# A change to a kernel

A Trainium2 kernel in raw Bass. Each change is traced through the code before it is run; then its result is given, and at the end why.

## The inputs

From the reference program:

~~~python
D_MODEL = 1024
BATCH = 1
SEQ = 256
DEPTH = 1
DEC_BATCH = 8
DEC_SEQ = 4
PAST_LEN = 1024
PAGE_SIZE = 128
NSA_HEADS = 8
NSA_KV_HEADS = 2
NSA_HEAD_DIM = 64
NSA_GROUP = NSA_HEADS // NSA_KV_HEADS
CMP_STRIDE = 16
CMP_BLOCK = 2 * CMP_STRIDE
CMP_HIDDEN = 256
SLC_BLOCK = 64
SLC_TOPK = 16
WINDOW = 512
NSA_QBLOCK = 64
SEL_FORCED = 1.0e4
ROPE_THETA = 10000.0
NSA_Q_W = NSA_HEADS * NSA_HEAD_DIM
NSA_KV_W = NSA_KV_HEADS * NSA_HEAD_DIM
HG_HEADS = 4
HG_DK = 128
HG_DV = 128
HG_CHUNK = 64
HG_W = HG_HEADS * HG_DK
HG_VW = HG_HEADS * HG_DV
N_EXPERTS = 32
TOP_K = 4
D_FF = D_MODEL
SWIGLU_LIMIT = 7.0
SWIGLU_ALPHA = 1.702
MOE_BLOCK = 256
LN_EPS = 1e-5
RMS_EPS = 1e-6
DN_ALPHA = (2 * DEPTH) ** 0.25
DN_BETA = (8 * DEPTH) ** -0.25
SPLITS = (NSA_Q_W, 6 * NSA_KV_W, 3 * NSA_HEADS, HG_W, HG_W, HG_VW, HG_VW, D_MODEL, D_MODEL)
D_IN = sum(SPLITS)
kernel_name = "nsa_hgrn2_gated_merge_moe_decoder_step"
~~~

The reference program's inputs, by name, type and shape:

~~~text
x_prompt: float32 [1, 256, 1024]
x_sample: float32 [8, 4, 1024]
cache_cmp_kv: float32 [1, 80, 128, 2, 2, 64]
cache_slc_kv: float32 [1, 80, 128, 2, 2, 64]
cache_win_kv: float32 [1, 8, 512, 2, 2, 64]
state_hgrn: float32 [1, 8, 4, 128, 128]
page_table: int32 [8, 8]
w_in: float32 [1, 1024, 5400]
pe_ck: float32 [1, 32, 64]
w_ck1: float32 [1, 2048, 256]
w_ck2: float32 [1, 256, 64]
pe_cv: float32 [1, 32, 64]
w_cv1: float32 [1, 2048, 256]
w_cv2: float32 [1, 256, 64]
hg_lb_logits: float32 [2, 512]
hg_norm_w: float32 [1, 128]
w_pa: float32 [1, 512, 1024]
w_pb: float32 [1, 512, 1024]
w_o: float32 [1, 1024, 1024]
ln1_g: float32 [1, 1024]
ln1_b: float32 [1, 1024]
w_router: float32 [1, 1024, 32]
b_router: float32 [1, 32]
w_gu: float32 [1, 32, 1024, 2048]
b_gu: float32 [1, 32, 2048]
w_dn: float32 [1, 32, 1024, 1024]
b_dn: float32 [1, 32, 1024]
ln2_g: float32 [1, 1024]
ln2_b: float32 [1, 1024]
~~~

## The kernel

This version passes the check below. Parts that the changes do not touch are left out, as marked.

~~~python
import math
from contextlib import ExitStack
import numpy as np
import concourse.bass as bass
from concourse import mybir
F32 = mybir.dt.float32
I32 = mybir.dt.int32
ALU = mybir.AluOpType
ACT = mybir.ActivationFunctionType
AXX = mybir.AxisListType.X
P = 128
D = 1024
KD = D // P
# ... lines 14 to 37 left out
NE = 32
CAP = 64
DF = D
# ... lines 41 to 52 left out
LAST_BANKS = [6, 2, 0]
# ... lines 54 to 57 left out
def constant_parts():
    i = np.arange(P)
    parts = {}
    parts["ident"] = np.eye(P)
# ... lines 62 to 82 left out
    for lv in (0, 1, 2):
        whole = parts["ident"] if lv == 0 else parts[f"level{lv}"]
# ... lines 85 to 138 left out
NSLOT, PIECES = 8, 6
# ... lines 140 to 142 left out
        self.engine, self.semaphore, self.count, self.values = engine, semaphore, 0, {}
# ... lines 144 to 150 left out
        def step(instruction, n=1):
# ... lines 152 to 154 left out
def trunk_kernel(nc, ins, outs):
    with ExitStack() as ctx:
# ... lines 157 to 161 left out
        psum = [ctx.enter_context(nc.psum_tensor(f"bank{b}", [P, 512], F32)) for b in range(8)]
# ... lines 163 to 167 left out
        ident = C("ident")
# ... lines 169 to 178 left out
        x_rows = part(big, 20480, [3, D])
# ... lines 180 to 193 left out
        w_pa = part(big, 0, [HG, D])
        w_pb = part(big, 4096, [HH, D])
# ... lines 196 to 230 left out
        ln1 = part(const, CONST_N - 2 * D, [2, D])
        h_rows = part(work, 0, [3, D])
        y_rows = part(work, 3 * D, [3, D])
# ... lines 234 to 260 left out
        ring_gu, ring_dn = ring_views([2, 2 * DF]), ring_views([4, D])
# ... lines 262 to 283 left out
        ln2 = [part(big, D * n, [D]) for n in range(2)]
        ln2_q = [part(big, 2 * D + D // 4 * n, [D // 4]) for n in range(2)]
# ... lines 286 to 288 left out
        ye_last, pgT_last = part(gates, 0, [512]), part(xT, 0, [3, P])
        h_perm, y_sum = y_rows, h_rows
        xe = [[part(gates, 0, [4, P]), part(xT, 0, [4, P])],
              [part(work, 2 * D + D // 4, [4, P]), part(gates, 3968, [4, P])]]
        pgT = part(gates, 512, [3, P])
        g_lim, u_lim, sg, act_rows = (part(gates, 896 + 512 * n, [512]) for n in range(4))
        act_T = part(gates, 2944, [4, P])
        ye = part(gates, 3456, [512])
        pick_rows = part(small, 0, [3, 2, CAP])
        pg = part(work, 6 * D, [2, 3, 2, CAP])
# ... lines 299 to 335 left out
        piece_free = sem("piece_free")
# ... lines 337 to 340 left out
        gathered, pg_turned, xe_copied, pgT_copied = sem("gathered"), sem("pg_turned"), sem("xe_copied"), sem("pgT_copied")
        gu_done, g_ready, u_ready, sg_ready = sem("gu_done"), sem("g_ready"), sem("u_ready"), sem("sg_ready")
        ug_ready, act_ready = sem("ug_ready"), sem("act_ready")
        act_turned, act_copied, ye_copied = sem("act_turned"), sem("act_copied"), sem("ye_copied")
        comb_done, y_added = sem("comb_done"), sem("y_added")
# ... lines 346 to 363 left out
        forerun = {"pe": [(s_, 1) for s_ in (pg_turned, act_turned)] + [(piece_free, PIECES)],
# ... lines 365 to 399 left out
        def score(pe, s, part_):
# ... lines 401 to 405 left out
            for b4 in range(4):
                own = slice(b4 * 32, (b4 + 1) * 32)
                last = pe.matmul(psum[1 + part_][own, :], q_own[:, 1, own], kt_stage[(12 * s + 4 * part_ + b4) % 8],
                                 start=True, stop=True, skip_group_check=True)
# ... lines 410 to 423 left out
        def _(sp):
# ... lines 425 to 551 left out
            def load_group(group, expert_at, last=False):
                for n in range(2 * NSLOT + 1, 4 * PIECES if last else 4 * PIECES + 2 * NSLOT + 1):
                    e, j = n // PIECES, n % PIECES
                    sp.wait_ge(piece_free, group * (4 * PIECES) + (n - NSLOT + 1 + PIECES))
                    load_piece((n - 1) % NSLOT, expert_at(e), j)
            for n in range(NSLOT + 1, 2 * NSLOT + 1):
                sp.wait_ge(piece_free, n - NSLOT + PIECES)
                load_piece((n - 1) % NSLOT, n // PIECES, n % PIECES)
# ... lines 560 to 570 left out
            sp.wait_ge(piece_free, group * (4 * PIECES) + (2 * NSLOT + 2 + PIECES))
            for n, name in enumerate(("ln2_g", "ln2_b")):
                sp.dma_start(ln2[n], ins[name].partition_broadcast(P).rearrange("p a n -> p (a n)")).then_inc(params_loaded, 16)
                for c in range(4):
                    sp.dma_start(ln2_q[n][NS * c:NS * (c + 1), :],
                                 ins[name][:, c * D // 4:(c + 1) * D // 4].partition_broadcast(NS).rearrange("p a n -> p (a n)"))\
                      .then_inc(params_loaded, 16)
            def store_half(t, half):
                cols = slice(half * 512, (half + 1) * 512)
                sp.dma_start(outs["y_p"][0, t * P:(t + 1) * P, cols], y_sum[:, t, cols]).then_inc(y_stored, 16)
            sp.wait_ge(y_ready, 2)
            sp.dma_start(outs["y_p"][0, 0:P, :], y_sum[:, 0, :]).then_inc(y_stored, 16)
# ... lines 583 to 585 left out
            sp.dma_start(outs["y_s"].rearrange("b t (c n) -> c (b t) n", c=4), y_sum[:, 2, 0:D // 4]).then_inc(y_stored, 16)
# ... lines 587 to 590 left out
        def _(pe):
            pe.wait_ge(const_loaded, 16)
            for _ in range(14):
                pe.matmul(psum[7][:, 0:P], ident, ident, start=True, stop=True)
            pe.wait_ge(x_loaded, 32)
            for t in range(2):
                for h in range(2):
                    for k in range(4):
                        last = pe.transpose(psum[2 * t + h][:, k * P:(k + 1) * P],
                                            x_rows[:, t, (4 * h + k) * P:(4 * h + k + 1) * P], ident)
                    last.then_inc(x_turned, 1)
            for k in range(KD):
                last = pe.transpose(psum[4][:, k * NS:(k + 1) * NS], x_rows[0:NS, 2, k * P:(k + 1) * P], ident[0:NS, 0:NS])
# ... lines 604 to 613 left out
            def level_scores(n):
# ... lines 615 to 623 left out
                for t, (t0, m) in enumerate(TILES[:LEVEL_TILES[n]]):
                    for h in range(HH):
                        out = psum[5 + t][:, h * P:(h + 1) * P] if t < 2 else psum[7][NS * h:NS * (h + 1), 0:NS]
                        last = pe.matmul(out, k[:, h, t0:t0 + m], q[:, h, t0:t0 + m], start=True, stop=True, skip_group_check=(t == 2))
                last.then_inc(level_done, 1)
            first_block()
            for g, (kind, j, n) in enumerate(GROUPS):
# ... lines 631 to 641 left out
                elif kind == "kT":
                    pe.wait_ge(kv_ready, 1)
                    for t, (t0, m) in enumerate(TILES):
                        last = pe.transpose(bank[:, t0:t0 + m], kv[0:m, t, (2 + 2 * n) * GD:(3 + 2 * n) * GD], ident[0:m, 0:m])
                elif BLOCKS[j][3]:
                    for k in range(KD):
                        if kind == "q":
                            for g2 in range(G):
                                head = g2 * HG + n
                                last = pe.matmul(bank[g2 * DH:(g2 + 1) * DH, 0:NT], w[:, k, head * DH:(head + 1) * DH], xTv[:, k, :],
                                                 start=(k == 0), stop=(k == KD - 1), skip_group_check=True)
# ... lines 653 to 655 left out
                else:
                    t0, m = TILES[n]
                    cols = BLOCKS[j][2]
                    if n == 2:
                        for k in range(KD):
                            for c in range(4):
                                last = pe.matmul(bank[32 * c:32 * c + NS, 0:cols // 4], xTv[:, k, t0:t0 + m],
                                                 w[:, k, c * cols // 4:(c + 1) * cols // 4],
                                                 start=(k == 0), stop=(k == KD - 1), skip_group_check=True)
# ... lines 665 to 677 left out
            for v in range(2):
                last = pe.transpose(psum[3][:, v * LP:(v + 1) * LP], pe_rows[0:LP, v, :], ident[0:LP, 0:LP])
            last.then_inc(codes_done, 1)
            pe.wait_ge(pairs_loaded, 16)
            for l in range(2):
                bank_clear(pe, l)
                for v in range(2):
                    last = pe.transpose(psum[l][:, v * P:(v + 1) * P], pair_rows[:, l, v, :], ident)
# ... lines 686 to 688 left out
            def turn_pages(u, first, end):
                for n in range(first, end):
# ... lines 691 to 698 left out
                    for j in range(4):
                        last = pe.transpose(psum[turns % 3][:, j * P:(j + 1) * P], pages[at % 3][:, j, l, v, :], ident)
# ... lines 701 to 790 left out
            for t, (t0, m) in enumerate(TILES):
                for h in range(HH):
                    if t < 2:
                        last = pe.transpose(psum[t][:, h * DK:(h + 1) * DK], hkF[:, h, t0:t0 + m], ident)
                    else:
                        last = pe.matmul(psum[2][NS * h:NS * (h + 1), 0:DK], hkF[:, h, t0:t0 + m], ident, start=True, stop=True,
                                         skip_group_check=True)
                last.then_inc(khat_turned, 1)
            block_keys(5)
            for t in range(2):
                for h in range(HH):
                    pe.matmul(psum[5 + t][:, h * DK:(h + 1) * DK], attv[t][:, h, :], hi[:, t, h * DK:(h + 1) * DK],
                              start=(h == 0), stop=False, skip_group_check=True)
            pe.wait_ge(c_copied, C_COPIES[6])
            for h in range(HH):
                own = slice(NS * h, NS * (h + 1))
                pe.matmul(psum[7][own, 0:DK], attv[2][own, :], hi[own, 2, 0:DK], start=True, stop=False, skip_group_check=True)
            for c in range(SEQ // CH):
# ... lines 809 to 817 left out
                if c:
                    pe.wait_ge(state_step, HH * c)
                    for h in range(HH):
                        last = pe.matmul(psum[5 + c // 2][rows, h * DK:(h + 1) * DK], hqF[:, h, CH * c:CH * (c + 1)],
                                         Sp[:, (c - 1) % 2, h * DK:(h + 1) * DK], start=False, stop=(c % 2 == 1),
                                         skip_group_check=True)
# ... lines 824 to 826 left out
            for b in range(DB):
                for h in range(HH):
                    last = pe.matmul(psum[7][NS * h:NS * (h + 1), 0:DK], qe_own[:, h, NS * b:NS * (b + 1)], S0[:, b, h, :],
                                     start=False, stop=(b == DB - 1), skip_group_check=True)
            last.then_inc(o_done, 1)
            def turn_outputs():
                pe.wait_ge(pcs_step, 2)
                pe.wait_ge(fill_copied, 2)
                for t in range(3):
                    pe.wait_ge(o_ready, t + 1)
                    if t < 2:
                        for h in range(HH):
                            last = pe.transpose(psum[5 + t][:, h * P:(h + 1) * P], o_rows[:, t, h * DK:(h + 1) * DK], ident)
                    else:
                        last = pe.transpose(psum[7][:, 0:HH * NS], o_rows[:, 2, 0:DK], ident)
# ... lines 842 to 888 left out
            def prompt_turn(it):
# ... lines 890 to 892 left out
                for i, blk in enumerate(PT_BLOCKS[it]):
# ... lines 894 to 899 left out
                    for n in range(4):
                        if blk is None:
                            last = pe.transpose(out[0:NCP, n * P:(n + 1) * P], pcs[:, it // 2, 4 * (it % 2) + n, :], ident)
                        else:
                            br, kb = blk
                            last = pe.transpose(out[:, n * P:(n + 1) * P], probs[it % 2][:, n, br, kb * P:(kb + 1) * P], ident)
                    last.then_inc(pt_turned, 1)
            def prompt_values(it):
# ... lines 908 to 910 left out
                for i, blk in enumerate(PT_BLOCKS[it]):
                    for g in range(G):
# ... lines 913 to 917 left out
                        last = pe.matmul(psum[7][g * DH:(g + 1) * DH, 0:2 * P], v, probsT[0:keys, i, 2 * g * P:2 * (g + 1) * P],
                                         start=(i == 0), stop=(blk is None), skip_group_check=True)
# ... lines 920 to 944 left out
            for s in range(2):
# ... lines 946 to 951 left out
                for b4 in range(4):
                    own = slice(b4 * 32, (b4 + 1) * 32)
                    pe.matmul(psum[0][own, 0:NCS], q_own[:, 0, own], ckT[:, 4 * s + b4, :], start=True, stop=True,
                              skip_group_check=True)
# ... lines 956 to 959 left out
                for i in range(12):
# ... lines 961 to 978 left out
                    for j in range(4):
                        rows = slc_rows[s][:, b4, 4 * part_ + j, 0, :] if part_ < 2 else win_rows[s][:, b4, j, 0, :]
                        last = pe.transpose(psum[KEY_BANK[n % 3]][:, j * P:(j + 1) * P], rows, ident)
# ... lines 982 to 990 left out
                for q in range(4):
# ... lines 992 to 999 left out
                    if q < 3:
                        for j in range(4):
                            c0 = (4 * q + j) * P if q < 2 else 1056 + j * P
                            last = pe.transpose(bank[:, j * P:(j + 1) * P], s_rows[:, c0:c0 + P], ident)
                    else:
                        pe.transpose(bank[0:NS, 0:P], s_rows[:, PAST:PAST + NS], ident)
                        pe.transpose(bank[0:NS, P:2 * P], s_rows[:, 1568:1568 + NS], ident)
                        last = pe.transpose(bank[0:NCS, 2 * P:3 * P], s_rows[:, 1600:1600 + NCS], ident)
# ... lines 1008 to 1010 left out
                for j in range(13):
# ... lines 1012 to 1014 left out
                    for b4 in range(4):
# ... lines 1016 to 1021 left out
                        last = pe.matmul(psum[7][own, branch * P:(branch + 1) * P], p, keys, start=(j == 0), stop=(j == 12),
                                         skip_group_check=True)
                for n in range(2):
                    last = pe.matmul(psum[7][:, n * P:(n + 1) * P], s_T[0:NS, 3, n * P:(n + 1) * P],
                                     kv[0:NS, 2, (3 + 2 * n) * GD:(4 + 2 * n) * GD], start=False, stop=True, skip_group_check=True)
# ... lines 1027 to 1031 left out
                pe.transpose(psum[7][:, 3 * P:4 * P], so_rows, ident).then_inc(spv_done, 1)
# ... lines 1033 to 1046 left out
            for k in range(KD):
                pe.wait_ge(mix_ready, k + 1)
                for c in range(4):
                    last = pe.matmul(psum[4][NS * c:NS * (c + 1), 0:D // 4], mixT[:, k, SEQ:NT], w_o[c // 2][:, k, c % 2 * (D // 4):(c % 2 + 1) * (D // 4)],
                                     start=(k == 0), stop=(k == KD - 1), skip_group_check=True)
            last.then_inc(wo_done, 1)
            pe.wait_ge(x_again, 96)
            pe.transpose(psum[0][:, 0:2 * KD], gb_rows[0:2 * KD, :], ident[0:2 * KD, 0:2 * KD]).then_inc(route_sent, 1)
# ... lines 1055 to 1062 left out
            def turn_r(i):
# ... lines 1064 to 1068 left out
                for k in range(4):
                    last = pe.transpose(psum[2 + i % 2][:, k * m:(k + 1) * m],
                                        h_rows[0:m, LN_ORDER[at], (4 * n + k) * P:(4 * n + k + 1) * P], ident[0:m, 0:m])
# ... lines 1072 to 1080 left out
            def keep_busy(n):
                for _ in range(n):
                    pe.matmul(psum[6][:, 0:2 * P], ident, const[:, 0:2 * P], start=True, stop=True)
# ... lines 1084 to 1103 left out
            pe.matmul(psum[7][:, 0:4 * NE], C("before"), select[:, :, :], start=True, stop=False, skip_group_check=True)
            for t in range(1, 4):
                last = pe.matmul(psum[7][:, t * NE:4 * NE], C("ones"), select[:, 0:4 - t, :], start=False, stop=(t == 3),
                                 skip_group_check=True)
# ... lines 1108 to 1110 left out
            def gather_sample(pair, half, bank=1):
# ... lines 1112 to 1114 left out
                for c in range(4):
                    d0 = (4 * half + c) * P
                    for m in range(2):
                        own = slice(m * DH, (m + 1) * DH)
                        pe.matmul(psum[bank][own, c * P:(c + 1) * P], h_perm[0:NS, 2, d0 + m * DH:d0 + (m + 1) * DH],
                                  pick_rows[0:NS, 2, :, :], start=(c == 0), stop=False, skip_group_check=True)
            def gather(pair, half, bank=1):
                for t in range(2):
                    if pair is 0:
                        pe.wait_ge(h_ready, 3 + 2 * t + half)
                    for c in range(4):
                        d0 = (4 * half + c) * P
                        last = pe.matmul(psum[bank][:, c * P:(c + 1) * P], h_perm[:, t, d0:d0 + P], pick_rows[:, t, :, :],
                                         start=False, stop=(t == 1), skip_group_check=True)
                last.then_inc(gathered, 1)
            def combine(i, t, bank=6):
                if bank == 6 and t < 2:
                    pe.wait_ge(y_added, i * 5 + 2 * t + 5)
                for half in range(2):
                    rows = slice(half * CAP, (half + 1) * CAP)
                    if t < 2:
                        last = pe.matmul(psum[bank + half][:, :], pgT[rows, t, :], ye[rows, :], start=True, stop=True)
                    else:
                        for c in (2 * half, 2 * half + 1):
                            last = pe.matmul(psum[bank][NS * c:NS * (c + 1), 0:D // 4], pgT[rows, 2, 0:NS],
                                             ye[rows, c % 2 * (D // 4):(c % 2 + 1) * (D // 4)], start=True, stop=True,
                                             skip_group_check=True)
                last.then_inc(comb_done, 1)
            def turn_gates(pair, of):
                pe.wait_ge(pg_ready, pair + 1)
                for t in range(3):
                    last = pe.transpose(psum[0][:, t * P:(t + 1) * P], pg[:, of, t, :, :].rearrange("p a n -> p (a n)"), ident)
                last.then_inc(pg_turned, 1)
            def bring_rows(t):
                for half in range(2):
                    pe.matmul(psum[LAST_BANKS[t] + half][:, :], ident, y_sum[:, t, half * 512:(half + 1) * 512],
                              start=True, stop=False, skip_group_check=True)
            def join_rows(t, gates_of, rows_of, last):
                for half in range(2):
                    rows = slice(half * CAP, (half + 1) * CAP)
                    if t < 2:
                        i = pe.matmul(psum[LAST_BANKS[t] + half][:, :], gates_of[rows, t, :], rows_of[rows, :], start=False, stop=last,
                                      skip_group_check=True)
                    else:
                        for c in (2 * half, 2 * half + 1):
                            i = pe.matmul(psum[LAST_BANKS[2]][NS * c:NS * (c + 1), 0:D // 4], gates_of[rows, 2, 0:NS],
                                          rows_of[rows, c % 2 * (D // 4):(c % 2 + 1) * (D // 4)], start=False, stop=last,
                                          skip_group_check=True)
                if last:
                    i.then_inc(comb_done, 1)
            def expert(group, q, closing=False):
                i, pair, of = group * 4 + q, group * 2 + q // 2, q % 2
                final, more_rows = closing and q == 3, not (closing and q >= 2)
                def piece(j):
                    n = PIECES * q + j
                    if group is 0 and n == NSLOT:
                        pe.wait_ge(extra_loaded, 16 + 32)
                        return NSLOT
                    at = n if group is 0 and n < NSLOT else n - 1
                    slot = at % NSLOT
                    pe.wait_ge(piece_loaded[slot], group * 48 + (16 * (at // NSLOT + 1) + (16 if slot < 4 else 0)))
                    return slot
                def weights_gu(slot, a, c0):
                    return extra_gu[a][:, c0:c0 + 512] if slot == NSLOT else ring_gu[slot][:, a, c0:c0 + 512]
                pe.wait_ge(u_ready, i + 1)
                for k in range(KD):
                    if of == 0 and k % 4 == 0:
                        pe.wait_ge(xe_copied, pair * 2 + 1 + k // 4)
                    if k % 2 == 0:
                        slot = piece(k // 2)
                    for n in range(2):
                        for half in range(2):
                            c0 = n * DF + half * 512
                            last = pe.matmul(psum[2 + n][half * CAP:(half + 1) * CAP, :], xe[q // 2][k // 4][:, k % 4, of * CAP:(of + 1) * CAP],
                                             weights_gu(slot, k % 2, c0), start=(k == 0), stop=False, skip_group_check=True)
                    if k % 2:
                        last.then_inc(piece_free, 1)
                pe.wait_ge(sel_ready, i + 1)
                pe.wait_ge(ye_copied, i + 1)
                if more_rows:
                    pe.wait_ge(xe_copied, i + 2)
                    gather_sample(pair + 1, of)
                for half in range(2):
                    pe.matmul(psum[5][half * CAP:(half + 1) * CAP, :], own_row[96:128, :],
                              bias[96:128, half * 512:(half + 1) * 512], start=True, stop=False, skip_group_check=True)
                for n in range(2):
                    rows = slice(32 + 32 * n, 64 + 32 * n)
                    for half in range(2):
                        last = pe.matmul(psum[2 + n][half * CAP:(half + 1) * CAP, :], own_row[rows, :],
                                         bias[rows, half * 512:(half + 1) * 512], start=False, stop=True, skip_group_check=True)
                last.then_inc(gu_done, 1)
                pe.wait_ge(pgT_copied, i + 1)
                if final:
                    pe.wait_ge(y_added, i * 5 + 5)
                    bring_rows(0)
                    join_rows(0, pgT, ye, False)
                    turn_gates(pair, of)
                else:
                    combine(i, 0)
                    if more_rows:
                        gather(pair + 1, of)
                pe.wait_ge(act_ready, i + 2)
                pe.wait_ge(act_copied, i + 1)
                for c in range(4):
                    last = pe.transpose(psum[4][:, c * P:(c + 1) * P], act_rows[:, c:512:4], ident)
# ... lines 1220 to 1225 stand in the diff
                for k in range(KD):
                    if k % 4 == 0:
                        slot = piece(4 + k // 4)
                    if k == KD - 1 and not final:
                        pe.wait_ge(y_added, i * 5 + 9)
                    for half in range(2):
                        last = pe.matmul(psum[5][half * CAP:(half + 1) * CAP, :], act_T[:, k % 4, (k // 4) * CAP:(k // 4 + 1) * CAP],
                                         ring_dn[slot][:, k % 4, half * 512:(half + 1) * 512], start=False, stop=(k == KD - 1),
# ... lines 1234 to 1242 stand in the diff
                gather_sample(0, half, 1 - half)
                gather(0, half, 1 - half)
            pe.wait_ge(params_loaded, 80)
            more = more_of(pe)
            rounds = more + 1
            for q in range(4):
                expert(0, q)
            with pe.Fori(1, more * (NE // 4) + (NE // 4 - 1)) as group:
                for q in range(4):
                    expert(group, q)
# ... lines 1253 to 1265 stand in the diff
            pe.matmul(psum[1][:, 8:9], mean_of, ln_sum[:, 3:4], start=True, stop=True).then_inc(quarter_done, 1)
        @block.scalar
        def _(act):
            def evacuate(which):
                for g in which:
                    kind, j, n = GROUPS[g]
                    act.wait_ge(proj_done, g + 1)
                    bank = psum[g % NB]
                    if kind == "kv" and n == 2:
                        c0, cb = BLOCKS[j][1] - C_KV, BLOCKS[j][2] // 4
                        for c in range(4):
                            i = act.activation(kv[0:NS, 2, c0 + c * cb:c0 + (c + 1) * cb], bank[32 * c:32 * c + NS, 0:cb], ACT.Copy)
                    elif kind == "kv":
                        c0, cols = BLOCKS[j][1] - C_KV, BLOCKS[j][2]
                        i = act.activation(kv[:, n, c0:c0 + cols], bank[:, 0:cols], ACT.Copy)
                    elif kind == "hg" and n == 2:
                        i = act.activation(hg[:, 2, 0:P], bank[:, 0:P], ACT.Silu)
                    elif kind == "hg":
                        i = act.activation(hg[:, n, :], bank[:, :], ACT.Silu)
                    elif kind == "hq":
                        i = act.activation(hq[:, n, :], bank[:, 0:NT], ACT.Silu)
                    else:
                        i = act.activation(hk[:, n, :], bank[:, 0:NT], ACT.Sigmoid)
                    i.then_inc(bank_free[g % NB], 1)
            def level_decay(n):
                act.wait_ge(diff_ready, n)
                act.activation(hF[:, :, :], hF[:, :, :], ACT.Abs).then_inc(decay_abs, 1)
                act.wait_ge(decay_abs, n)
                act.activation(hF[:, :, :], hF[:, :, :], ACT.Exp, scale=-1.0).then_inc(decay_ready, 1)
            act.dma_start(page_ids[:, :], ins["page_table"].rearrange("b q -> (b q)")[None, :]).then_inc(ids_loaded, 16)
            for t in range(2):
                act.wait_ge(x_turned, 2 * t + 2)
                act.activation(xTv[:, 4:8, t * P:(t + 1) * P], psum[2 * t + 1][:, :].rearrange("p (k n) -> p k n", k=4),
                               ACT.Copy).then_inc(x_copied, 1)
            act.wait_ge(const_loaded, 16)
            for k in range(KD // 2):
                act.wait_ge(piece_loaded[k], 16)
            act.dma_start(const[:, P:CONST_N], ins["consts"][:, P:CONST_N]).then_inc(const_loaded, 16)
            for r in range(2):
                act.dma_start(lb_rows[:, r, :], ins["hg_lb_logits"][r].rearrange("(h k) -> k h", k=DK)).then_inc(small_loaded, 16)
            for v, name in enumerate(("k", "v")):
                act.dma_start(w2[:, v, :, :], ins[f"w_c{name}2"][0].rearrange("(m p) d -> p m d", p=P)).then_inc(small_loaded, 16)
                act.dma_start(pe_rows[0:LP, v, :], ins[f"pe_c{name}"][0].rearrange("(a l) d -> a (l d)", l=2)).then_inc(small_loaded, 16)
            act.dma_start(norm_w, ins["hg_norm_w"].partition_broadcast(P).rearrange("p a n -> p (a n)")).then_inc(small_loaded, 16)
            evacuate(last_of["kv"])
            for g in last_of["kv"]:
                evacuated(act, g)
            act.activation(bgate[:, 0:2, :], kv[:, 0:2, 6 * GD:KVW], ACT.Sigmoid).then_inc(gates_ready, 1)
            act.activation(bgate[0:NS, 2, :], kv[0:NS, 2, 6 * GD:KVW], ACT.Sigmoid).then_inc(gates_ready, 1)
# ... lines 1315 to 1325 left out
            def copy_units(u, first, end):
                for n in range(first, end):
# ... lines 1328 to 1332 left out
                    copy_turned(lambda o, i: act.activation(o, i, ACT.Copy), u, b3, v, l, 0, turns).then_inc(xt_act, 1)
# ... lines 1334 to 1340 left out
            for l in range(2):
                act.wait_ge(xt_turned, l + 1)
                copy_prompt(lambda o, i: act.activation(o, i, ACT.Copy), l, 0).then_inc(xt_act, 1)
# ... lines 1344 to 1369 left out
            for t in range(3):
# ... lines 1371 to 1375 left out
                act.activation(o_rows[:, t, 0:n], psum[5 + t][:, 0:n], ACT.Copy).then_inc(o_copied, 1)
# ... lines 1377 to 1379 left out
            def copy_past(it):
                act.wait_ge(ps_done, it + 1)
                for n in range(4):
                    act.wait_ge(ps_step, 4 * it + n + 1)
                    act.activation(probs[it % 2][:, n, :, 0:P], psum[n][:, :].rearrange("p (b n) -> p b n", b=2)[:, :, 0:P],
                                   ACT.Copy).then_inc(ps_act, 1)
# ... lines 1386 to 1393 left out
            def copy_prompt_probs(it):
                for i, blk in enumerate(PT_BLOCKS[it]):
# ... lines 1396 to 1398 left out
                    act.activation(probsT[0:keys, i, :], psum[5 + n % 2][0:keys, :], ACT.Copy).then_inc(pt_copied, 1)
            def take_gates(f):
                act.wait_ge(fill_done, f + 1)
                act.activation(gatesT[:, f, :], psum[FILL_BANK[f]][:, 0:NT], ACT.Copy).then_inc(fill_copied, 1)
# ... lines 1403 to 1418 left out
            def copy_key(n):
# ... lines 1420 to 1422 left out
                act.activation(kt_stage[n % 8], psum[KEY_BANK[n % 3]][:, :], ACT.Copy).then_inc(key_copied, 1)
            for s in range(2):
# ... lines 1425 to 1434 left out
                act.activation(s_rows[:, 1056 + DT:1568], psum[3][:, DT:WIN], ACT.Copy).then_inc(rows_act, 1)
# ... lines 1436 to 1440 left out
                for q in range(4):
                    n = 4 * s + q
                    act.wait_ge(st_turned, n + 1)
                    if q < 3:
                        act.activation(s_T[:, q, :], psum[4 + n % 2][:, :], ACT.Copy).then_inc(st_copied, 1)
                    else:
                        act.activation(s_T[0:NS, q, 0:2 * P], psum[4 + n % 2][0:NS, 0:2 * P], ACT.Copy)
                        act.activation(s_T[0:NCS, q, 2 * P:3 * P], psum[4 + n % 2][0:NCS, 2 * P:3 * P], ACT.Copy).then_inc(st_copied, 1)
# ... lines 1449 to 1456 left out
            def copy_hT(i, at, n):
                t0, m = TILES[LN_ORDER[at]]
                act.wait_ge(hT_turned, i + 1)
                act.activation(hT[:, 4 * n:4 * n + 4, t0:t0 + m], psum[2 + i % 2][:, 0:4 * m].rearrange("p (k n) -> p k n", k=4),
                               ACT.Copy).then_inc(hT_copied, 1)
            act.wait_ge(wo_done, 1)
            for c in range(4):
                act.activation(y_rows[0:NS, 2, c * D // 4:(c + 1) * D // 4], psum[4][NS * c:NS * (c + 1), 0:D // 4], ACT.Copy).then_inc(wo_copied, 1)
            deviation(0)
            copy_hT(0, 0, 0)
            copy_hT(1, 0, 1)
            copy_hT(2, 1, 0)
            copy_hT(3, 2, 0)
            deviation(1)
            copy_hT(4, 1, 1)
            act.wait_ge(h_ready, 2)
            for c in range(4):
                act.activation(y_sum[NS * c:NS * (c + 1), 2, 0:D // 4].rearrange("p (q a) -> p a q", a=4),
                               h_perm[0:NS, 2, c // 2 * 512:(c // 2 + 1) * 512].rearrange("p (a q) -> p a q", a=4)[:, :, c % 2 * DH:(c % 2 + 1) * DH],
                               ACT.Copy, scale=ALPHA).then_inc(y_started, 1)
            def start_rows(t):
                act.wait_ge(h_ready, 4 + 2 * t)
                act.activation(y_sum[:, t, :].rearrange("p (j q a) -> p j a q", j=2, a=4),
                               h_perm[:, t, :].rearrange("p (j a q) -> p j a q", j=2, a=4), ACT.Copy, scale=ALPHA).then_inc(y_started, 1)
            start_rows(0)
            copy_hT(5, 2, 1)
            deviation(2)
            for at, t in enumerate(LN_ORDER):
                act.wait_ge(negtop_ready, at + 1)
                act.activation(gate[:, t, :], logits[:, t, :], ACT.Exp, bias=negtop[:, t:t + 1]).then_inc(ex_ready, 1)
            start_counts(act, "act")
            def take_rows(pair_at, half, n, bank=1):
                act.wait_ge(gathered, n)
                act.activation(xe[pair_at][half], psum[bank][:, :].rearrange("p (c n) -> p c n", c=4), ACT.Copy).then_inc(xe_copied, 1)
            def take_gates_turned(i, to):
                act.wait_ge(pg_turned, i + 2)
                act.activation(to, psum[0][:, 0:3 * P].rearrange("p (t n) -> p t n", t=3), ACT.Copy).then_inc(pgT_copied, 1)
            def expert(group, q, closing=False):
                i = group * 4 + q
                final, more_rows = closing and q == 3, not (closing and q >= 2)
                act.wait_ge(g_ready, i + 1)
                act.wait_ge(act_ready, i + 1)
                act.activation(sg, g_lim, ACT.Sigmoid, scale=1.702).then_inc(sg_ready, 1)
                if final:
                    take_gates_turned(i, pgT_last)
                elif more_rows:
                    take_rows(1 - q // 2, q % 2, i + 3)
                act.wait_ge(act_turned, i + 2)
                act.wait_ge(piece_free, i * PIECES + PIECES)
# ... lines 1506 to 1512 stand in the diff
                    take_gates_turned(i, pgT)
            for half in range(2):
                take_rows(0, half, half + 1, 1 - half)
            start_rows(1)
            more = more_of(act)
            with act.Fori(0, more * (NE // 4) + (NE // 4 - 1)) as group:
                for q in range(4):
                    expert(group, q)
            for q in range(4):
                expert(more * (NE // 4) + (NE // 4 - 1), q, closing=True)
            act.activation(ln_rstd[:, 3:4], C("ones")[:, 0:1], ACT.Sqrt)
            def end_deviation(t):
                act.wait_ge(ln_var, 4 + t)
                act.activation(ln_rstd[:, t:t + 1], ln_rstd[:, t:t + 1], ACT.Sqrt).then_inc(ln_rms, 1)
            for t in range(3):
                end_deviation(t)
        @block.gpsimd
        def _(pool):
            pool.wait_ge(kv_ready, 1)
            n_stored = 0
            for s, name in enumerate(("cmp", "slc", "win")):
                c0 = s * 2 * GD
                pool.dma_start(outs[f"{name}_p"].rearrange("a b (t p) v g d -> p (a b t) (v g d)", p=P),
                               kv[:, 0:2, c0:c0 + 2 * GD]).then_inc(stored if s else cmp_rows_stored, 16)
                o = outs[f"{name}_s"]
                if name == "win":
                    continue
                pool.dma_start(o.rearrange("a b t v g d -> (a b t) (v g d)"), kv[0:NS, 2, c0:c0 + 2 * GD]).then_inc(stored, 16)
                n_stored += 1 + (s > 0)
            pool.wait_ge(wo_loaded, 32)
            for v in range(2):
                pool.tensor_tensor(w1_sum[:, v, :, :], w1[:, v, 0:8, :], w1[:, v, 8:LP, :], ALU.add).then_inc(wsum_ready, 1)
            for n in range(1, len(LEVELS)):
                pool.wait_ge(decay_ready, n)
                pool.wait_ge(level_done, n)
                pool.tensor_tensor(hkF[:, :, :], hk[:, :, :], hF[:, :, :], ALU.mult).then_inc(kf_ready, 1)
            pool.dma_start(outs["win_s"][0, :, 0:WIN - DT].rearrange("b r v g d -> b (r v g d)"),
                           ins["cache_win_kv"][0, :, DT:WIN].rearrange("b r v g d -> b (r v g d)")).then_inc(stored, 16)
            for b in range(DB):
                pool.dma_start(outs["win_s"][0, b, WIN - DT:WIN].rearrange("r v g d -> r (v g d)"),
                               kv[b * DT:(b + 1) * DT, 2, c0:c0 + 2 * GD]).then_inc(stored, 16)
            n_stored += 2 + DB
            pool.wait_ge(gates_ready, 2)
            pool.dma_start(gate_scratch.rearrange("c (t x) -> t c x", x=G * HG),
                           bgate[0:NS, 2, :].rearrange("p (c x) -> p c x", c=3)).then_inc(gscratch, 16)
            pool.wait_ge(gscratch, 16)
            for s in range(2):
                pool.dma_start(sgate[:, s, :], gate_scratch[:, s * P:(s + 1) * P].rearrange("c r -> r c")).then_inc(gscratch, 16)
            pool.wait_ge(state_step, HH * 4)
# ... lines 1562 to 1591 left out
        def _(dve):
# ... lines 1593 to 1682 left out
            def add_level(n):
                dve.wait_ge(level_done, n + 1)
                mask = C("ident") if n == 0 else C(f"level{LEVELS[n]}")
# ... lines 1686 to 2068 left out
            dve.memset(ye, 0.0).then_inc(ye_copied, 1)
            dve.memset(pgT, 0.0).then_inc(pgT_copied, 1)
# ... lines 2071 to 2217 left out
                dve.wait_ge(g_ready, i + 1)
                dve.scalar_tensor_tensor(out=u_lim, in0=u_lim, scalar=1.0, in1=g_lim, op0=ALU.add, op1=ALU.mult).then_inc(ug_ready, 1)
                dve.wait_ge(ug_ready, i + 2)
                dve.wait_ge(sg_ready, i + 2)
                dve.wait_ge(act_turned, i + 1)
                dve.tensor_tensor(act_rows, u_lim, sg, ALU.mult).then_inc(act_ready, 1)
                if after is not None:
                    select_row(after)
            def add_rows(i):
                for t in range(3):
                    dve.wait_ge(comb_done, i * 3 + t + 1)
                    dve.wait_ge(y_added, i * 5 + 5)
                    if t == 2:
                        y = y_sum[:, 2, 0:D // 4]
                        dve.tensor_tensor(y, y, psum[6][:, 0:D // 4], ALU.add).then_inc(y_added, 1)
                        continue
                    for half in range(2):
                        y = y_sum[:, t, half * 512:(half + 1) * 512]
                        dve.tensor_tensor(y, y, psum[6 + half][:, :], ALU.add).then_inc(y_added, 1)
            dve.tensor_copy(own_all.rearrange("p (r n) -> p r n", r=5), C("heads0").unsqueeze(1).broadcast_to([P, 5, NE])).then_inc(own.next("ln_step"), 1)
            for r in range(5):
                dve.tensor_scalar(place_all[:, :, r * NE:(r + 1) * NE], place, -float(r * CAP), None, ALU.add).then_inc(own.next("ln_step"), 1)
            dve.wait_ge(own.semaphore, own.count)
            select_row(0)
            dve.wait_ge(y_started, 6)
            more = more_of(dve)
            with dve.Fori(0, more * (NE // 2) + (NE // 2 - 1)) as pair:
                pick_slots(pair + 1)
                for of in range(2):
                    activate(pair * 2 + of, pair * 2 + (of + 1))
                    add_rows(pair * 2 + of)
            last_one = more * NE + (NE - 1)
            activate(last_one - 1, last_one)
            add_rows(last_one - 1)
            activate(last_one, None)
            dve.wait_ge(params_loaded, 240)
            step = own.chain("end_step", 0)
            def end_stats(t, at):
                for half in range(2):
                    dve.bn_stats(ln_parts[:, t, half, :], psum[LAST_BANKS[t] + half][:, :]).then_inc(own.next("ln_step"), 1)
                dve.wait_ge(own.semaphore, own.count)
                step(dve.bn_aggr(ln_mean[:, t, :], ln_parts[:, t, :, :]))
                dve.tensor_scalar(ln_rstd[:, t:t + 1], ln_mean[:, t, 1:2], LN_EPS, None, ALU.add).then_inc(ln_var, 1)
            def end_scale(t, at):
                dve.wait_ge(ln_rms, 4 + at)
                step(dve.reciprocal(ln_rstd[:, t:t + 1], ln_rstd[:, t:t + 1]))
            def end_apply(t, half):
                cols = slice(half * 512, (half + 1) * 512)
                x = y_sum[:, t, cols]
# ... lines 2267 to 2280 stand in the diff
            step(dve.tensor_copy(ln_sum[:, 0:2], psum[1][:, 0:2]))
            step(dve.tensor_tensor(ln_sum[:, 2:3], ln_mean[:, 2, 0:1], ln_sum[:, 0:1], ALU.subtract))
            dve.tensor_tensor(ln_sum[:, 3:4], ln_sum[:, 2:3], ln_sum[:, 2:3], ALU.mult).then_inc(quarter_ready, 1)
            end_apply(0, 1)
            dve.wait_ge(quarter_done, 3)
            dve.tensor_scalar(ln_rstd[:, 2:3], psum[1][:, 8:9], ln_sum[:, 1:2], LN_EPS, ALU.add, ALU.add).then_inc(ln_var, 1)
            end_scale(1, 1)
            end_apply(1, 0)
            y = y_sum[:, 2, 0:D // 4]
            step(dve.scalar_tensor_tensor(out=y, in0=q, scalar=ln_sum[:, 0:1], in1=ln2_q[0], op0=ALU.subtract, op1=ALU.mult))
            dve.wait_ge(ln_rms, 6)
            step(dve.reciprocal(ln_rstd[:, 2:3], ln_rstd[:, 2:3]))
            dve.scalar_tensor_tensor(out=y, in0=y, scalar=ln_rstd[:, 2:3], in1=ln2_q[1], op0=ALU.mult, op1=ALU.add).then_inc(y_ready, 1)
            end_apply(1, 1)
_INS = ["x_prompt", "x_sample", "cache_cmp_kv", "cache_slc_kv", "cache_win_kv", "state_hgrn", "page_table",
        "w_in", "pe_ck", "w_ck1", "w_ck2", "pe_cv", "w_cv1", "w_cv2", "hg_lb_logits", "hg_norm_w",
        "w_pa", "w_pb", "w_o", "ln1_g", "ln1_b", "w_router", "b_router", "w_gu", "b_gu", "w_dn", "b_dn",
        "ln2_g", "ln2_b"]
_OUTS = [("y_p", (1, SEQ, D)), ("y_s", (DB, DT, D)),
         ("cmp_p", (DEPTH, 1, SEQ, 2, G, DH)), ("cmp_s", (DEPTH, DB, DT, 2, G, DH)),
         ("slc_p", (DEPTH, 1, SEQ, 2, G, DH)), ("slc_s", (DEPTH, DB, DT, 2, G, DH)),
         ("win_p", (DEPTH, 1, SEQ, 2, G, DH)), ("win_s", (DEPTH, DB, WIN, 2, G, DH)),
         ("state_p", (DEPTH, 1, HH, DK, DK)), ("state_s", (DEPTH, DB, HH, DK, DK))]
def kernel(**inputs):
    import concourse.bacc as _bacc
    from concourse.bass_utils import run_bass_kernel_spmd as _run
    nc = _bacc.Bacc("TRN2", target_bir_lowering=False, num_devices=1)
    arrays, ins, outs = {}, {}, {}
    for name in _INS:
        a = np.ascontiguousarray(inputs[name])
        arrays[f"in_{name}"] = a
        ins[name] = nc.dram_tensor(f"in_{name}", a.shape, mybir.dt.from_np(a.dtype), kind="ExternalInput").ap()
    arrays["in_consts"] = np.ascontiguousarray(np.concatenate(list(PARTS.values()), axis=1))
    ins["consts"] = nc.dram_tensor("in_consts", (P, CONST_N), F32, kind="ExternalInput").ap()
    for name, shape in _OUTS:
        outs[name] = nc.dram_tensor(f"out_{name}", shape, F32, kind="ExternalOutput").ap()
    trunk_kernel(nc, ins, outs)
    r = _run(nc, [arrays], core_ids=[0])
    return tuple(r.results[0][f"out_{name}"] for name, _ in _OUTS)
~~~

## The check

Each version is built for the chip and then run in the instruction-level simulator with its race detector on. The run must end, and the outputs must be finite and agree with the reference within bounds. A version can fail by a data race, a semaphore race, a deadlock, NaN or inf, wrong values, a read of memory that it has not written, or a refusal by the build. The simulator fills memory that was never written with NaN and refuses most reads of bytes that still belong to an earlier tile.

## Change 1, to the kernel above

~~~diff
--- before.py
+++ after.py
@@ -1220,6 +1220,10 @@
                 last.then_inc(act_turned, 1)
                 if final:
                     bring_rows(1)
+                    join_rows(1, pgT, ye, False)
+                    pe.wait_ge(pgT_copied, i + 2)
+                    pe.matmul(psum[LAST_BANKS[2]][:, 0:D // 4], ident, y_sum[:, 2, 0:D // 4], start=True, stop=False, skip_group_check=True)
+                    join_rows(2, pgT, ye, False)
                 else:
                     combine(i, 1)
                 pe.wait_ge(act_copied, i + 2)
@@ -1234,9 +1238,7 @@
                                          skip_group_check=True)
                     if k % 4 == 3:
                         last.then_inc(piece_free, 1)
-                if final:
-                    join_rows(1, pgT, ye, False)
-                else:
+                if not final:
                     combine(i, 2)
                     turn_gates(pair, of)
             for half in range(2):
@@ -1253,13 +1255,10 @@
             for q in range(4):
                 expert(more * (NE // 4) + (NE // 4 - 1), q, closing=True)
             last_one = rounds * NE
-            pe.wait_ge(pgT_copied, last_one + 1)
-            pe.wait_ge(ye_copied, last_one + 1)
+            pe.wait_ge(ye_copied, last_one + 2)
             join_rows(0, pgT_last, ye_last, True)
-            pe.matmul(psum[LAST_BANKS[2]][:, 0:D // 4], ident, y_sum[:, 2, 0:D // 4], start=True, stop=False, skip_group_check=True)
-            join_rows(2, pgT, ye, False)
+            join_rows(1, pgT_last, ye_last, True)
             join_rows(2, pgT_last, ye_last, True)
-            join_rows(1, pgT_last, ye_last, True)
             pe.wait_ge(quarter_ready, 4)
             pe.matmul(psum[1][:, 0:2], mean_of, ln_mean[:, 2, :], start=True, stop=True).then_inc(quarter_done, 1)
             pe.wait_ge(quarter_ready, 5)
@@ -1506,7 +1505,7 @@
                 act.activation(act_T, psum[4][:, :].rearrange("p (c n) -> p c n", c=4), ACT.Copy).then_inc(act_copied, 1)
                 act.wait_ge(piece_free, i * PIECES + 2 * PIECES)
                 if final:
-                    act.activation(ye_last, psum[5][:, :], ACT.Copy).then_inc(ye_copied, 1)
+                    act.activation(ye_last[:, 0:256], psum[5][:, 0:256], ACT.Copy).then_inc(ye_copied, 1)
                 else:
                     act.wait_ge(comb_done, i * 3 + 3)
                     act.activation(ye, psum[5][:, :], ACT.Copy).then_inc(ye_copied, 1)
@@ -2267,14 +2266,16 @@
                 step(dve.scalar_tensor_tensor(out=x, in0=psum[LAST_BANKS[t] + half][:, :], scalar=ln_mean[:, t, 0:1],
                                               in1=ln2[0][:, cols], op0=ALU.subtract, op1=ALU.mult))
                 dve.scalar_tensor_tensor(out=x, in0=x, scalar=ln_rstd[:, t:t + 1], in1=ln2[1][:, cols], op0=ALU.mult, op1=ALU.add).then_inc(y_ready, 1)
+            dve.wait_ge(piece_free, last_one * PIECES + 2 * PIECES)
+            dve.tensor_copy(ye_last[:, 256:512], psum[5][:, 256:512]).then_inc(ye_copied, 1)
             dve.wait_ge(comb_done, last_one * 3 + 1)
             end_stats(0, 0)
             dve.wait_ge(comb_done, last_one * 3 + 2)
+            end_stats(1, 1)
+            dve.wait_ge(comb_done, last_one * 3 + 3)
             q = psum[LAST_BANKS[2]][:, 0:D // 4]
             step(dve.bn_stats(ln_parts[:, 2, 0, :], q))
             dve.bn_aggr(ln_mean[:, 2, :], ln_parts[:, 2, 0:1, :]).then_inc(quarter_ready, 1)
-            dve.wait_ge(comb_done, last_one * 3 + 3)
-            end_stats(1, 1)
             end_scale(0, 0)
             end_apply(0, 0)
             dve.wait_ge(quarter_done, 2)
~~~

### Trace

1. The diff, in its order.
 - PE, final expert, after `act_turned`: `join_rows(1, pgT, ye, False)` on banks 2 and 3; a wait `pgT_copied >= i + 2`; an identity matmul of `y_sum[:, 2, 0:256]` into bank 0; `join_rows(2, pgT, ye, False)` on bank 0.
 - PE, after the down projection: the old `join_rows(1, pgT, ye, False)` goes.
 - PE tail: the `pgT_copied` wait goes, the `ye_copied` wait becomes `last_one + 2`, and the closing joins run 0, 1, 2.
 - ScalarE: the final copy out of bank 5 shrinks to columns 0:256.
 - VectorE: a new wait on `piece_free`, then a copy of bank 5 columns 256:512 into `ye_last[:, 256:512]`, which increments `ye_copied`.
 - VectorE: statistics of t=1 move ahead of t=2, and the `comb_done` waits are swapped to match.

2. Count of `pgT_copied`. The memset gives 1, and each expert's `take_gates_turned` gives 1. Take one round: NE = 32, final i = 31. Experts 0..30 bring it to 32, and the final copy into `pgT_last` makes 33 = i + 2. The old tail wait was `last_one + 1` with PE's `last_one = 32`, also 33. Could the earlier wait block the work it depends on? The final copy needs `pg_turned >= i + 2`, raised by `turn_gates(pair, of)` earlier in the same expert, and ScalarE performs it before waiting for `act_turned`. No cycle exists. With more rounds both sides grow by 32 per round.

3. Bank 0 reuse. `turn_gates` writes `psum[0][:, 0:384]` and ScalarE reads it into `pgT_last`. The new identity matmul overwrites columns 0:256 of bank 0. The wait at 33 is met only by that read's completion, so the overwrite follows it. `start=True` covers all 128 partitions, hence all four quadrants. The four NS-row pieces (32 rows each) then accumulate on columns 0:256 with their bits set.

4. Readiness of `y_sum[:, 2]`. The final expert waits for `y_added >= i * 5 + 5` before `bring_rows(0)`. `add_rows(i)` adds 2 + 2 + 1, with t=2 last. For i = 31 the threshold is 160. Its middle-trip analogue, i = 15, is 80, the value after `add_rows(14)` if the count starts at 5, as `add_rows(0)` waiting for 5 requires. So 160 includes the t=2 addition of expert 30. The early read is ordered.

5. The join of t=1 before the down projection. Banks 2 and 3 held gate and up rows; `bring_rows(1)` already overwrote them at this place. PE has waited for `act_ready >= i + 2`, and VectorE's activation product follows its reads. `join_rows(1, pgT, ye, False)` needs expert 30's gates and rows: `pgT_copied >= i + 1` and `ye_copied >= i + 1` were waited for above. ScalarE writes `ye_last` and `pgT_last`, not `ye` or `pgT`, in the final expert. Moving the additions keeps the same terms, and banks 2 and 3 are not used by the down projection, which targets bank 5.

6. The closing counts. `comb_done` reaches 93 after experts 0..30. The three final joins raise 94 (banks 6, 7), 95 (banks 2, 3), 96 (bank 0). VectorE's `last_one` is 31 and it waits for 94 then `end_stats(0, 0)`, 95 then `end_stats(1, 1)`, 96 then statistics of bank 0. Each wait names the proper bank. `ln_var` still rises for t=0, t=1 and then t=2, in ScalarE's loop order. `quarter_ready` follows the bank 0 statistics and PE waits for it only after all joins, so no circular wait appears.

7. Count of `ye_copied`. Memset 1 plus 31 copies gives 32; ScalarE's half and VectorE's half add 2, giving 34 = PE's 32 + 2. Can one half satisfy an earlier wait? The last earlier PE wait is i + 1 = 32, and both halves wait for `piece_free` of the final down projection, which PE issues after that wait. The wait for 34 needs both increments in either order. No semaphore ambiguity follows.

8. Bytes of `ye_last`. It lies at `gates` 0:512, shared with `xe[0][0]`. The final experts use `xe[1]`, and PE's reads of `xe[0][0]` precede the final `piece_free` increments, matmuls completing in program order. VectorE's half 256:512 and ScalarE's half 0:256 are disjoint in SBUF. Together they cover all 512 columns before the joins. Reading fp32 PSUM with `tensor_copy` is legal on VectorE.

9. Bank 5 itself. ScalarE: `act.wait_ge(piece_free, i * PIECES + 2 * PIECES)`, then `psum[5][:, 0:256]`. VectorE: `dve.wait_ge(piece_free, last_one * PIECES + 2 * PIECES)`, then `psum[5][:, 256:512]`. With i = last_one = 31 both thresholds are 31 * 6 + 12 = 198. The final increment of the down projection releases both engines together. Is there something that makes one read follow the other?

10. ScalarE's earlier work is the `act_T` copy, finished before the down projection. VectorE's earlier work is `activate(last_one, None)` and the wait for `params_loaded`; neither waits for ScalarE's bank 5 read. ScalarE waits for nothing from VectorE between the `piece_free` wait and its copy. `ye_copied` is waited for only by PE, after both. The reads have no edge either way.

11. Do disjoint columns help? Bank 5 is one 2 KiB bank: columns 0:256 are bytes 0:1024, columns 256:512 are bytes 1024:2048, in the same 128 partitions and all four quadrants. The Trainium skill's PSUM page says that ScalarE and VectorE reading one bank and quadrant together raise `PSUM_COLLISION`, disjoint columns included, and that colliding readers mostly get wrong data. Each read takes hundreds of cycles after a common release, so overlap is likely. Before the change ScalarE alone read this bank for the final copy.

12. Weighing. The joins, counts, bank 0 reuse and statistics order close. The uncovered place is the pair of reads of bank 5, released at 198 on two engines without order. No address overlaps, so a detector looking only at bytes would let it through; one that guards PSUM by bank would stop here. The forecast is a PSUM bank conflict between ScalarE's and VectorE's halves of the bank 5 copy.

Verdict before the run: it fails with a data race (chance of passing: 34 in 100).

### Result

The version failed with a data race.

~~~text
PsumBankConflict: PSUM bank conflict (core 0): Activation READ(bank5) and the earlier DVE READ(bank5) both use PSUM bank 5, partitions 0-31, and nothing orders them: the earlier instruction is DVE instruction #914 and engine Activation is only synchronized with DVE instructions through #913.
Prior Instruction I-8340 : DVE TensorCopy wait:S[piece_free]>=R[DVE_tmp_8337] out=[dt.float32@gates_set+256:[[4608, 128], [1, 256]]] in=[dt.float32@bank5_set+256:[[512, 128], [1, 256]]]  update:S[ye_copied]++1
Current Instruction I-6642 : ACT Activation wait:S[piece_free]>=R[Activation_tmp_6639] out=[dt.float32@gates_set:[[4608, 128], [1, 256]]] in=[dt.float32@bank5_set:[[512, 128], [1, 256]], 0, 1, 0] func=ActivationFunctionType.Copy  update:S[ye_copied]++1
~~~

## Trying a fix

Step 11 found this fault: DVE I-8340 and ACT I-6642, both released by `piece_free`, read bank 5 in shared quadrants without an edge. Ordering or separate quadrants would repair it; splitting at partition `CAP` gives each engine two quadrants and keeps the copy shared.

~~~diff
--- before.py
+++ after.py
@@ -1506,5 +1506,5 @@
                 act.wait_ge(piece_free, i * PIECES + 2 * PIECES)
                 if final:
-                    act.activation(ye_last[:, 0:256], psum[5][:, 0:256], ACT.Copy).then_inc(ye_copied, 1)
+                    act.activation(ye_last[0:CAP, :], psum[5][0:CAP, :], ACT.Copy).then_inc(ye_copied, 1)
                 else:
                     act.wait_ge(comb_done, i * 3 + 3)
@@ -2268,5 +2268,5 @@
                 dve.scalar_tensor_tensor(out=x, in0=x, scalar=ln_rstd[:, t:t + 1], in1=ln2[1][:, cols], op0=ALU.mult, op1=ALU.add).then_inc(y_ready, 1)
             dve.wait_ge(piece_free, last_one * PIECES + 2 * PIECES)
-            dve.tensor_copy(ye_last[:, 256:512], psum[5][:, 256:512]).then_inc(ye_copied, 1)
+            dve.tensor_copy(ye_last[CAP:P, :], psum[5][CAP:P, :]).then_inc(ye_copied, 1)
             dve.wait_ge(comb_done, last_one * 3 + 1)
             end_stats(0, 0)
~~~

ScalarE takes partitions 0-63 and VectorE 64-127, so no quadrant of bank 5 has two readers, and the two pieces cover all of `ye_last`. Both increments stay, so PE's wait for `last_one + 2` still counts both copies. The remaining risk is a second fault hidden behind the conflict, in the moved joins or the reordered statistics; their counts close at 94, 95 and 96, so that risk looks small. Chance of passing: 88 in 100.

The patched version passed the check.

The run confirms that the repaired program passes the check with the copy still shared by both engines, though the patched version was not run on a chip. The patch cures the fault: the reads still have no edge, and need none in different quadrants. It adds no wait. It gives up the split by columns, so each engine now reads all 512 columns of `CAP` partitions.

## Why change 1 failed

The Trainium skill's PSUM page decides the case: ScalarE and VectorE must not access one bank and quadrant at once, even for two reads, while different quadrants of one bank run clean. Before the change, only one engine made this copy. A chip would likely be harmed, since one increment releases both reads, and the page reports `PSUM_COLLISION` and mostly wrong data for such an overlap.

The trace in hindsight. The forecast was right, and steps 9 to 11 decided it. Step 4 takes the starting value of 5 for `y_added` from the wait in `add_rows`, because the lines that bring the count to 5 are left out. Step 5 likewise rests on left-out VectorE reads of banks 2 and 3. Step 12 left open whether the detector guards PSUM by bank or only by bytes; the message settles that it guards by bank and partition group, and the patched version, with its unordered reads in different quadrants, agrees. That version keeps the early joins, the bank 0 reuse, both `ye_copied` increments and the new statistics order, so the simulator accepts those, which agrees with steps 2 to 7.

To carry over. When two of TensorE, ScalarE and VectorE access PSUM, for reads or writes alike, check whether they touch the same quadrant of one bank and, if they do, whether something orders the two accesses. Disjoint columns and a shared release semaphore give no protection; different banks or a split along quadrant boundaries do.
